# A change to a kernel

A Trainium2 kernel in raw Bass. Each change is traced through the code before it is run; then its result is given, and at the end why.

## The inputs

From the reference program:

~~~python
D_MODEL = 1024
BATCH = 1
SEQ = 256
DEPTH = 1
A_HEADS = 4
A_DK = 128
A_DV = 128
A_W = A_HEADS * A_DK
A_CONV = 4
A_CHUNK = 64
B_CH = 512
B_KERNEL = 31
C_QHEADS = 8
C_KVHEADS = 2
C_HD = 64
C_QW = C_QHEADS * C_HD
C_KW = C_KVHEADS * C_HD
C_WINDOW = 128
REL_BUCKETS = 32
REL_MAX_DIST = 128
N_BRANCH = 3
N_EXPERTS = 32
TOP_K = 4
D_EXPERT = 1024
SWIGLU_LIMIT = 7.0
SWIGLU_ALPHA = 1.702
LN_EPS = 1e-5
RMS_EPS = 1e-6
DEEPNORM_ALPHA = (2 * DEPTH) ** 0.25
DEEPNORM_BETA = (8 * DEPTH) ** -0.25
IN_SPLITS = (A_W, A_W, A_W, A_W, A_HEADS, A_HEADS, 2 * B_CH, C_QW, C_KW, C_KW, N_BRANCH * D_MODEL)
N_IN = sum(IN_SPLITS)
kernel_name = "hybrid_deltanet_conformer_swa_moe"
F32 = jnp.float32
_drawn_inputs = setup_inputs
def setup_inputs(seed: int = 0) -> dict:
    key = jax.random.key(seed)
    ks = jax.random.split(key, 32)
    L, D, E, F = DEPTH, D_MODEL, N_EXPERTS, D_EXPERT
    nrm = lambda i, shape, scale: jax.random.normal(ks[i], shape, F32) * scale
    a_log = jnp.log(jax.random.uniform(ks[5], (L, A_HEADS), F32, 1.0, 16.0))
    dt = jnp.exp(jax.random.uniform(ks[6], (L, A_HEADS), F32, math.log(1e-3), math.log(1e-1)))
    a_dt_bias = dt + jnp.log(-jnp.expm1(-dt))
    return {
        "x": nrm(0, (BATCH, SEQ, D), 1.0),
        "ln_in_g": 1.0 + nrm(1, (D,), 0.02),
        "ln_in_b": nrm(2, (D,), 0.02),
        "rel_bias": nrm(3, (REL_BUCKETS, C_QHEADS), 0.5),
        "w_in": nrm(4, (L, D, N_IN), D ** -0.5),
        "a_conv_w": nrm(7, (L, A_CONV, 3 * A_W), A_CONV ** -0.5),
        "a_log": a_log,
        "a_dt_bias": a_dt_bias,
        "a_norm_g": 1.0 + nrm(8, (L, A_DV), 0.02),
        "w_a_out": nrm(9, (L, A_W, D), A_W ** -0.5 * DEEPNORM_BETA),
        "b_dw_w": nrm(10, (L, B_KERNEL, B_CH), B_KERNEL ** -0.5),
        "b_dw_b": nrm(11, (L, B_CH), 0.02),
        "b_ln_g": 1.0 + nrm(12, (L, B_CH), 0.02),
        "b_ln_b": nrm(13, (L, B_CH), 0.02),
        "w_b_out": nrm(14, (L, B_CH, D), B_CH ** -0.5 * DEEPNORM_BETA),
        "c_sinks": nrm(15, (L, C_QHEADS), 1.0),
        "w_c_out": nrm(16, (L, C_QW, D), C_QW ** -0.5 * DEEPNORM_BETA),
        "w_out": nrm(17, (L, D, D), D ** -0.5 * DEEPNORM_BETA),
        "ln1_g": 1.0 + nrm(18, (L, D), 0.02),
        "ln1_b": nrm(19, (L, D), 0.02),
        "w_router": nrm(20, (L, D, E), D ** -0.5),
        "b_router": nrm(21, (L, E), 0.01),
        "w1": nrm(22, (L, E, D, 2 * F), D ** -0.5),
        "b1": nrm(23, (L, E, 2 * F), 0.02),
        "w2": nrm(24, (L, E, F, D), F ** -0.5 * DEEPNORM_BETA),
        "b2": nrm(25, (L, E, D), 0.02),
        "ln2_g": 1.0 + nrm(26, (L, D), 0.02),
        "ln2_b": nrm(27, (L, D), 0.02),
    }
def setup_inputs(seed=0):
    import zlib
    import numpy as np
    out = dict(_drawn_inputs(seed))
    spreads = {}
    factors = {'rel_bias': 2.75,
     'a_log': 5.309,
     'a_norm_g': 21.361,
     'b_dw_b': 3.35,
     'b_ln_g': 18.666,
     'b_ln_b': 20.588,
     'c_sinks': 8.0,
     'b_router': 6.251,
     'b1': 8.0,
     'b2': 6.452,
     'ln2_g': 7.861,
     'ln2_b': 8.728}
    for name, (base, spread) in spreads.items():
        noise = np.random.default_rng([zlib.crc32(name.encode()), seed]).standard_normal(out[name].shape)
        drawn = base * np.exp(spread * noise) if base else spread * noise
        out[name] = __import__('jax').numpy.asarray(drawn.astype(out[name].dtype))
    for name, factor in factors.items():
        out[name] = (out[name] * factor).astype(out[name].dtype)
    return out
~~~

## The kernel

This version passes the check below. Parts that the changes do not touch are left out, as marked.

~~~python
import math
import numpy as np
import concourse.bass as bass
from concourse import mybir
from contextlib import ExitStack
P = 128
D = 1024
S = 256
DC = D // P
ST = S // P
AH = 4
CH = 64
NB = 4
KB = 31
KA = 4
NE = 32
F = 1024
W1C = 4
NARROW, WIDE = 64, 128
ALPHA = 2.0 ** 0.25
LEVELS = 6
QH, HD = 8, 64
O_AQ, O_AK, O_AV, O_AZ, O_AB, O_BV, O_BG, O_CQ, O_CK, O_G = 0, 512, 1024, 1536, 2048, 2056, 2568, 3080, 3592, 3848
N_IN = 6920
C_ID, C_TRI, C_SUF, C_STR, C_LVL = 0, 128, 256, 384, 512
C_TRI128 = C_LVL + LEVELS * P
C_ONES = C_TRI128 + P
C_IOTA1 = C_ONES + P
C_IOTA0 = C_IOTA1 + P
C_OH = C_IOTA0 + NE
C_I512 = C_OH + 384
C_I128 = C_I512 + P
N_C = C_I128 + P
H_ACW = 0
H_BW = H_ACW + 12 * KA
H_BB = H_BW + NB * KB
H_BG = H_BB + NB
H_BN = H_BG + NB
H_AN = H_BN + NB
N_H = H_AN + 1
R_ALOG, R_DT, R_SINK, R_BR = 0, 4, 8, 16
N_R = R_BR + NE
# ... lines 43 to 66 left out
    seen = (dist >= 0) & (dist < P)
# ... lines 68 to 71 left out
def mixer_jobs():
    jobs = [f"hT{t}{h}" for t in range(ST) for h in range(2)]
    jobs += ["relvec"]
    jobs += ["projBV0", "projBV1", "projBG0", "projBG1", "ab", "CK", "CV"]
    jobs += ["gcol", "grow0", "grow1", "brow0", "brow1"]
    jobs += ["projK0", "projK1", "projQ0", "projQ1", "ssK0", "ssK1", "projV0", "projV1", "projZ0", "ssQ0", "ssQ1"]
    jobs += ["kk0", "kk1", "ktok0", "ktok1", "projZ1", "qk0", "qk1", "vtok0", "vtok1", "projC0", "trT0", "trT1", "projC1"]
    fill = [f"projG{g}{h}" for g in range(6) for h in range(2)]
    attn = []
    for n in range(6):
        attn += [[f"sc{n}"], [f"pt{n}"], [f"pv{n}"]]
    attn = [attn[0], attn[3]] + [x for n in range(6) for x in ([attn[3 * n + 1]] + ([attn[3 * n + 6]] if n < 4 else []) + [attn[3 * n + 2]])]
    for l in range(1, LEVELS):
        jobs += [f"lp{l}0", f"lp{l}1"] + (fill[:1] if l == 3 else [])
        fill = fill[1:] if l == 3 else fill
        if l < LEVELS - 1:
            jobs += [f"lt{l}0", f"lt{l}1"]
        jobs += [f"lu{l}0", f"lu{l}1"] + fill[:1]
        fill = fill[1:]
    jobs += ["wT0", "wT1"]
    k = 0
    for n in range(4):
        jobs += [f"vn{n}"] + fill[:1]
        for x in attn[k:k + 2]:
            jobs += x
        k += 2
        if n == 1:
            jobs += ["bmean"]
        if n == 2:
            jobs += ["bvar"]
        jobs += [f"oT{n}"]
        if n < 3:
            jobs += [f"dS{n}"] + fill[1:2]
        fill = fill[2:]
        for x in attn[k:k + 2]:
            jobs += x
        k += 2
    rest = attn[k:]
    for x, y in zip(rest, ["yB0", "yB1", "yB2", "yB3"] + [None] * len(rest)):
        jobs += x + ([y] if y else [])
    jobs += [y for y in ("yB0", "yB1", "yB2", "yB3") if y not in jobs]
    assert not fill
    jobs += ["rms0", "rms1"]
    jobs += ["yC0", "yC1", "yC2", "yC3", "yA0", "yA1", "yA2", "yA3"]
    jobs += ["mix00", "mix01", "mix10", "mix11"]
    for t in range(ST):
        jobs += [f"h1T{t}0", f"h1T{t}1", f"router{t}"]
    jobs += ["rank", "count", "combT"]
    return jobs
JOBS = mixer_jobs()
BANK = {name: n % 8 for n, name in enumerate(JOBS)}
FILL = {name: n // 8 + 1 for n, name in enumerate(JOBS)}
TILES = ["BV", "BG", "M", "K", "Q", "V", "Z", "C", "G0", "G1", "G2", "G3", "G4", "G5", "WB", "WC", "WA", "WO0", "WO1"]
TILE = {name: n for n, name in enumerate(TILES)}
LAST_JOB = {"BV": "projBV1", "BG": "projBG1", "M": "CV", "K": "projK1", "Q": "projQ1", "V": "projV1", "Z": "projZ1",
            "C": "projC1", "WB": "yB3", "WC": "yC3", "WA": "yA3", "WO0": "mix10", "WO1": "mix11"}
LAST_JOB.update({f"G{g}": f"projG{g}1" for g in range(6)})
NT = len(TILES)
def build(nc, x, lnp, rel, w_in, wa, wb, wc, wo, chan, rows, w_router, w1, b1, w2, b2, cst, out):
    f32, i32, u32 = mybir.dt.float32, mybir.dt.int32, mybir.dt.uint32
    ALU, ACT, AX = mybir.AluOpType, mybir.ActivationFunctionType, mybir.AxisListType
    ctx = ExitStack()
    with ctx:
        def sb(name, shape, dt=f32):
            return ctx.enter_context(nc.sbuf_tensor(name, shape, dt))
        def sem(name):
            return ctx.enter_context(nc.semaphore(name))
        w1s = sb("w1s", [P, W1C, 4096])
        w2s = sb("w2s", [P, 2, 4096])
        consts = sb("consts", [P, N_C])
        chp = sb("chp", [P, N_H])
        rowp = sb("rowp", [P, N_R])
        lngb = sb("lngb", [P, 2, D])
        h = sb("h", [P, ST, D])
        gh = sb("gh", [P, 32, S])
        gates = gh[:, 0:24, :]
        hT = gh[:, 24:32, :]
        w2x = gh[:, :, :].rearrange("p a b -> p (a b)").rearrange("p (q c) -> p q c", q=2)
        arena = sb("arena", [P, 13, 1024])
# ... lines 151 to 154 left out
        def a4(k, n=4):
            return arena[:, k, :].rearrange("p (n c) -> p n c", n=n)
        def w2v(k, n=4):
            return w2s[:, k // 4, (k % 4) * 1024:(k % 4 + 1) * 1024].rearrange("p (n c) -> p n c", n=n)
# ... lines 159 to 177 left out
        bias = w2s[:, 1, 0:2048].rearrange("p (h k) -> p h k", h=8)
        ssc = w2s[:, 1, 2048:3072].rearrange("p (n k) -> p n k", n=2)
        pts = w2s[:, 1, 3072:4096].rearrange("p (n k) -> p n k", n=2)
        wT = at
        oaT = tm
        ocT = kT
        vn = arena[:, 2, 0:512].rearrange("p (n c) -> p n c", n=AH)
# ... lines 185 to 207 left out
        def col(a, b):
            return small[:, a:b]
# ... lines 210 to 232 left out
        rel_d = nc.dram_tensor("relative_vector", (8, P, 384), f32)
        rel_toep = bass.AP(rel_d.ap().tensor, 127, [[383, P], [P * 384, 8], [1, 256]])
        bk = [ctx.enter_context(nc.psum_tensor(f"bank{b}", [P, 512], f32))[:, :] for b in range(8)]
# ... lines 236 to 239 left out
        x_in = [sem(f"x_in{t}") for t in range(ST)]
        params_in, wr_in = sem("params_in"), sem("wr_in")
        ln_in = [sem(f"ln_in{k}") for k in range(3)]
        tile_in = [sem(f"tile_in{k}") for k in range(W1C)]
        w2_in = [[sem(f"w2_in{par}{q}") for q in range(2)] for par in range(2)]
        rel_out, rel_in, store = sem("rel_out"), sem("rel_in"), sem("stored")
        dve_step, act_step, pool_step = sem("dve_step"), sem("act_step"), sem("pool_step")
        names = ("pad_zero relvec_sb ln_used var_ready sd_ready h_ready hT_ready bvin bgate bglu conv_in conv_out silu_done "
                 "sq_ready l2_sd l2_ready beta_ready aa_ready expu g_ready ealog_rd gcs_ready egc_ready eg_ready "
                 "brow_ready dmin dexp dt_ready at_ready qk_ready kb_ready vb_ready mst_ready t_ready u_ready p1_ready "
                 "qd_ready z_ready cq_ready ck_ready cv_ready gates_ready bconv bcent bsq bsd bnorm bsilu wT_ready vn_ready oT_ready st_ready "
# ... lines 251 to 254 left out
        sm = {n: sem(n) for n in names}
        def wait_fill(eng, job):
            eng.wait_ge(filled[BANK[job]], FILL[job])
        block = ctx.enter_context(nc.Block())
        @block.sync
        def _(sp):
            for t in range(ST):
                sp.dma_start(h[:, t, :], x[t * P:(t + 1) * P, :]).then_inc(x_in[t], 16)
            def load_ln(k):
                sp.dma_start(lngb[:, :, :], bass.AP(lnp.tensor, 2 * D * k, [[0, P], [D, 2], [1, D]])).then_inc(ln_in[k], 16)
            load_ln(0)
            sp.dma_start(consts[:, :], cst).then_inc(params_in, 16)
            sp.dma_start(chp[:, :], chan).then_inc(params_in, 16)
            sp.dma_start(rowp[:, :], bass.AP(rows.tensor, 0, [[0, P], [1, N_R]])).then_inc(params_in, 16)
            sp.dma_start(relw[0:32, :], rel).then_inc(params_in, 16)
            def load_tile(name):
                n = TILE[name]
                if n >= W1C:
                    wait_fill(sp, LAST_JOB[TILES[n - W1C]])
                s = n % W1C
                v8 = w1s[:, s, :].rearrange("p (k c) -> p k c", k=DC)
                v4 = w1s[:, s, :].rearrange("p (k c) -> p k c", k=4)
                def cols(a, b):
                    return w_in[:, a:b].rearrange("(k p) c -> p k c", p=P)
                if name == "M":
                    sp.dma_start(v8[:, :, 0:8], cols(O_AB, O_AB + 8)).then_inc(tile_in[s], 16)
                    sp.dma_start(v8[:, :, 128:384], cols(O_CK, O_CK + 256)).then_inc(tile_in[s], 16)
                elif name in ("WA", "WB"):
                    src = wa if name == "WA" else wb
                    sp.dma_start(v4, src.rearrange("(k p) c -> p k c", p=P)).then_inc(tile_in[s], 16)
                elif name == "WC":
                    for g in range(2):
                        sp.dma_start(v4[64 * g:64 * g + 64, :, :],
                                     wc[256 * g:256 * g + 256, :].rearrange("(j c) n -> c j n", c=64)).then_inc(tile_in[s], 16)
                elif name in ("WO0", "WO1"):
                    c = 512 * int(name[2])
                    sp.dma_start(v8, wo[:, c:c + 512].rearrange("(k p) c -> p k c", p=P)).then_inc(tile_in[s], 16)
                elif name == "C":
                    dst = w1s[:, s, :].rearrange("p (k j g c) -> p k g j c", k=DC, j=4, g=2)
                    for k in range(DC):
                        for g in range(2):
                            sp.dma_start(dst[:, k, g], w_in[k * P:(k + 1) * P, O_CQ + 256 * g:O_CQ + 256 * g + 256]
                                         .rearrange("p (j c) -> p j c", j=4)).then_inc(tile_in[s], 16)
                else:
                    base = {"BV": O_BV, "BG": O_BG, "K": O_AK, "Q": O_AQ, "V": O_AV, "Z": O_AZ}.get(name)
                    if base is None:
                        base = O_G + 512 * int(name[1])
                    sp.dma_start(v8, cols(base, base + 512)).then_inc(tile_in[s], 16)
            for n, name in enumerate(TILES):
                load_tile(name)
                if n == 4:
                    sp.wait_ge(sm["relvec_sb"], 1)
                    sp.dma_start(rel_d[:, :, :], relv.rearrange("h (o c) -> h o c", o=1).broadcast_to([8, P, 384])).then_inc(rel_out, 16)
                    sp.wait_ge(rel_out, 16)
                    sp.dma_start(bias, rel_toep).then_inc(rel_in, 16)
            def load_w1(e, j):
                s = (NT + j) % W1C
                src = w1[e, 256 * j:256 * j + 256, :] if isinstance(e, int) else \
                    w1[bass.ds(e, 1), 256 * j:256 * j + 256, :].rearrange("o d c -> (o d) c")
                sp.dma_start(w1s[:, s, :].rearrange("p (k c) -> p k c", k=2), src.rearrange("(k p) c -> p k c", p=P)).then_inc(tile_in[s], 16)
            def load_w2(e, par, q):
                dst = (w2s, w2x)[par][:, q, :].rearrange("p (k c) -> p k c", k=4)
                src = w2[e, 512 * q:512 * q + 512, :] if isinstance(e, int) else \
                    w2[bass.ds(e, 1), 512 * q:512 * q + 512, :].rearrange("o d c -> (o d) c")
                sp.dma_start(dst, src.rearrange("(k p) c -> p k c", p=P)).then_inc(w2_in[par][q], 16)
            sp.wait_ge(sm["mixer_done"], 2)
            load_ln(1)
# ... lines 322 to 324 left out
            for j in range(W1C):
                wait_fill(sp, LAST_JOB[TILES[NT - W1C + j]])
                load_w1(0, j)
            load_w2(0, 0, 0)
            load_w2(0, 0, 1)
            sp.wait_ge(sm["ln_used"], 2)
            load_ln(2)
            sp.wait_ge(sm["mask_ready"], 1)
# ... lines 333 to 335 left out
            def window_before(e):
                return sp.value_load(tab_i[0:1, bass.ds(e + 2 * NE, 1)], min_val=0, max_val=2 * NE)
            def load_first(e):
                last = window_before(e)
                for j in range(W1C):
                    sp.wait_ge(sm["w1_used"], last * 4 + (j + 1))
                    load_w1(e, j)
# ... lines 343 to 352 left out
            for t in range(ST):
                sp.wait_ge(sm["h_ready"], 2 * ST + t + 1)
                sp.dma_start(out[t * P:(t + 1) * P, :], h[:, t, :]).then_inc(store, 16)
            sp.wait_ge(store, 16 * ST)
        @block.gpsimd
        def _(pool):
            pool.wait_ge(params_in, 64)
            pool.wait_ge(sm["at_ready"], 2)
            wait_fill(pool, "vtok1")
            for l in range(1, LEVELS):
                if l > 1:
                    wait_fill(pool, f"lp{l - 1}1")
                m = consts[:, C_LVL + l * P:C_LVL + (l + 1) * P].rearrange("p (o c) -> p o c", o=1).broadcast_to([P, 8, P])
                pool.tensor_tensor(mst, at, m, ALU.mult).then_inc(sm["mst_ready"], 1)
        @block.scalar
        def _(act):
            def drain(job, ins):
                ins.then_inc(drained[BANK[job]], 1)
            def bank(job):
                wait_fill(act, job)
                return bk[BANK[job]]
            n_act = [0]
            def link(ins):
                n_act[0] += 1
                ins.then_inc(act_step, 1)
                act.wait_ge(act_step, n_act[0])
            A = nc.scalar.activation
            act.wait_ge(sm["pad_zero"], 1)
            for t in range(ST):
                act.wait_ge(sm["var_ready"], t + 1)
                A(rstd[:, t:t + 1], mv[:, t, 1:2], ACT.Sqrt, bias=eps5).then_inc(sm["sd_ready"], 1)
            for t in range(ST):
                for hh in range(2):
                    j = f"hT{t}{hh}"
                    link(A(hT[:, 4 * hh:4 * hh + 4, t * P:(t + 1) * P], bank(j).rearrange("p (k c) -> p k c", k=4), ACT.Copy))
                    act.sem_inc(drained[BANK[j]], 1)
                    act.sem_inc(sm["hT_ready"], 1)
            j = "relvec"
            link(A(relv, bank(j)[0:8, 0:384], ACT.Copy))
            act.sem_inc(drained[BANK[j]], 1)
            act.sem_inc(sm["relvec_sb"], 1)
            def proj(job, dst, func=ACT.Copy):
                drain(job, A(dst, bank(job).rearrange("p (n c) -> p n c", n=2), func))
            proj("projBV0", bv[:, 0:2, KB - 1:])
            proj("projBV1", bv[:, 2:4, KB - 1:])
            proj("projBG0", bacc[:, 0:2, :], ACT.Sigmoid)
            j = "projBG1"
            link(A(bacc[:, 2:4, :], bank(j).rearrange("p (n c) -> p n c", n=2), ACT.Sigmoid))
            act.sem_inc(drained[BANK[j]], 1)
            act.sem_inc(sm["bgate"], 1)
            j = "ab"
# ... lines 404 to 429 left out
            def conv_in(x_):
                for hh in range(2):
                    j = f"proj{x_}{hh}"
                    link(A(convin[:, base[x_] + 2 * hh:base[x_] + 2 * hh + 2, KA - 1:], bank(j).rearrange("p (n c) -> p n c", n=2), ACT.Copy))
                    act.sem_inc(drained[BANK[j]], 1)
                act.sem_inc(sm["conv_in"], 1)
            def silu(x_, n):
                act.wait_ge(sm["conv_out"], n)
                link(A(dstT[x_], dstT[x_], ACT.Silu))
                act.sem_inc(sm["silu_done"], 1)
            def l2(x_, n):
                if n > 1:
                    wait_fill(act, "ssK1")
                link(A(sq, dstT[x_], ACT.Square))
                act.sem_inc(sm["sq_ready"], 1)
            def l2_root(x_):
                for hh in range(2):
                    j = f"ss{x_}{hh}"
                    link(A(sq[:, 2 * hh:2 * hh + 2, :], bank(j).rearrange("p (n c) -> p n c", n=2), ACT.Sqrt, bias=eps6))
                    act.sem_inc(drained[BANK[j]], 1)
                act.sem_inc(sm["l2_sd"], 1)
# ... lines 451 to 458 left out
            l2("Q", 2)
            l2_root("Q")
            def gate_z(hh):
                drain(f"projZ{hh}", A(az[:, 2 * hh:2 * hh + 2, :], bank(f"projZ{hh}").rearrange("p (n c) -> p n c", n=2), ACT.Silu))
            gate_z(0)
            silu("V", 3)
            gate_z(1)
            for hh in range(2):
                j = f"projC{hh}"
                link(A(cq[:, 2 * hh:2 * hh + 2, :], bank(j).rearrange("p (n c) -> p n c", n=2), ACT.Copy))
                act.sem_inc(drained[BANK[j]], 1)
            act.sem_inc(sm["cq_ready"], 1)
            def gate(job):
                k = 4 * int(job[5]) + 2 * int(job[6])
                drain(job, A(gates[:, k:k + 2, :], bank(job).rearrange("p (n c) -> p n c", n=2), ACT.Sigmoid))
            def level_p(job):
                t = int(job[3])
                link(A(p1[:, 4 * t:4 * t + 4, :], bank(job).rearrange("p (n c) -> p n c", n=4), ACT.Copy))
                act.sem_inc(drained[BANK[job]], 1)
                act.sem_inc(sm["p1_ready"], 1)
            def w_t(job):
                t = int(job[2])
                link(A(wT[:, 4 * t:4 * t + 4, :], bank(job).rearrange("p (n c) -> p n c", n=4), ACT.Copy, scale=-1.0))
                act.sem_inc(drained[BANK[job]], 1)
                act.sem_inc(sm["wT_ready"], 1)
            def v_new(job):
                r = 64 * (int(job[2]) % 2)
                link(A(vn[r:r + 64, :, :], bank(job)[r:r + 64, :].rearrange("p (n c) -> p n c", n=4), ACT.Copy))
                act.sem_inc(drained[BANK[job]], 1)
                act.sem_inc(sm["vn_ready"], 1)
            def o_t(job):
                n = int(job[2])
                link(A(oaT.rearrange("p a b -> p (a b)").rearrange("p (n c) -> p n c", n=4)[:, :, n * CH:(n + 1) * CH],
                       bank(job)[:, 0:256].rearrange("p (n c) -> p n c", n=4), ACT.Copy))
                act.sem_inc(drained[BANK[job]], 1)
                act.sem_inc(sm["oT_ready"], 1)
            def softmax(n):
                heads, keys = (4, 128) if n < 2 else (2, 256)
                act.wait_ge(sm["ssc_ready"], n + 1)
                for k in range(heads):
                    hd = 4 * n + k if n < 2 else 2 * (n - 2) + k
                    A(ssc[:, n % 2, k * keys:(k + 1) * keys], ssc[:, n % 2, k * keys:(k + 1) * keys], ACT.Exp,
                      bias=mxx[:, n, k:k + 1], accum_out=smx[:, n, k:k + 1])
                    ins = A(esk[:, n, k:k + 1], rowp[:, R_SINK + hd:R_SINK + hd + 1], ACT.Exp, bias=mxx[:, n, k:k + 1])
                ins.then_inc(sm["pexp"], 1)
            def p_t(job):
                n = int(job[2])
                link(A(pts[:, n % 2, :], bank(job), ACT.Copy))
                act.sem_inc(drained[BANK[job]], 1)
                act.sem_inc(sm["pt_ready"], 1)
            def p_v(job):
                n = int(job[2])
                g, j0, nh, q0 = (n, 0, 4, 0) if n < 2 else ((n - 2) // 2, 2 * (n % 2), 2, P)
                r = 64 * g
                link(A(ocT[r:r + 64, j0:j0 + nh, q0:q0 + P], bank(job)[r:r + 64, 0:nh * P].rearrange("p (n c) -> p n c", n=nh), ACT.Copy))
                act.sem_inc(drained[BANK[job]], 1)
                act.sem_inc(sm["oc_ready"], 1)
            def b_var(job):
                drain(job, A(tmpb, bank(job)[:, 0:256], ACT.Sqrt, bias=eps5))
                act.wait_ge(drained[BANK[job]], FILL[job])
                act.sem_inc(sm["bsd"], 1)
                act.wait_ge(sm["bnorm"], 1)
                for c in range(NB):
                    ins = A(bacc[:, c, :], bacc[:, c, :], ACT.Silu, bias=chp[:, H_BN + c:H_BN + c + 1], scale=chp[:, H_BG + c:H_BG + c + 1])
                ins.then_inc(sm["bsilu"], 1)
            def b_square(job):
                act.wait_ge(sm["bcent"], 1)
                A(bv[:, :, 0:S], bacc, ACT.Square).then_inc(sm["bsq"], 1)
# ... lines 527 to 592 left out
        def _(dve):
            V = nc.vector
            n_dve = [0]
            def link(ins):
                n_dve[0] += 1
                ins.then_inc(dve_step, 1)
                dve.wait_ge(dve_step, n_dve[0])
            def signal(ins, *sems):
                link(ins)
                for s in sems:
                    dve.sem_inc(s, 1)
            def bank(job):
                wait_fill(dve, job)
                return bk[BANK[job]]
            def layer_norm(k, t):
                for q in range(2):
                    V.bn_stats(stats[:, t, q, :], h[:, t, 512 * q:512 * q + 512]).then_inc(dve_step, 1)
                    n_dve[0] += 1
                dve.wait_ge(dve_step, n_dve[0])
                V.bn_aggr(mv[:, t, :], stats[:, t, :, :].rearrange("p a b -> p (a b)")).then_inc(sm["var_ready"], 1)
                dve.wait_ge(ln_in[k], 16)
                dve.wait_ge(sm["sd_ready"], ST * k + t + 1)
                link(V.reciprocal(rstd[:, t:t + 1], rstd[:, t:t + 1]))
                link(V.tensor_scalar(h[:, t, :], h[:, t, :], mv[:, t, 0:1], rstd[:, t:t + 1], ALU.subtract, ALU.mult))
                link(V.tensor_tensor(h[:, t, :], h[:, t, :], lngb[:, 0, :], ALU.mult))
                signal(V.tensor_tensor(h[:, t, :], h[:, t, :], lngb[:, 1, :], ALU.add), sm["h_ready"])
                if t == ST - 1:
                    dve.sem_inc(sm["ln_used"], 1)
# ... lines 621 to 625 left out
            for t in range(ST):
                dve.wait_ge(x_in[t], 16)
                layer_norm(0, t)
            signal(V.memset(bv[:, :, 0:KB - 1], 0.0))
            dve.wait_ge(params_in, 64)
            dve.wait_ge(sm["bgate"], 1)
            link(V.tensor_tensor(bv[:, :, KB - 1:], bv[:, :, KB - 1:], bacc, ALU.mult))
            dve.wait_ge(sm["beta_ready"], 1)
# ... lines 634 to 679 left out
                dve.sem_inc(sm["conv_out"], 1)
            def l2(dstT, n, scale):
                dve.wait_ge(sm["l2_sd"], n)
                link(V.reciprocal(sq, sq))
                signal(V.scalar_tensor_tensor(dstT, dstT, scale, sq, ALU.mult, ALU.mult), sm["l2_ready"])
# ... lines 685 to 696 left out
                signal(V.tensor_tensor(at[:, 4 * t:4 * t + 4, :], at[:, 4 * t:4 * t + 4, :], dt_[:, 4 * t:4 * t + 4, :], ALU.mult), sm["at_ready"])
# ... lines 698 to 724 left out
            def conv_b(count):
                for k, c in taps[done[0]:done[0] + count]:
                    w = chp[:, H_BW + c * KB + k:H_BW + c * KB + k + 1]
                    if k == 0:
                        V.tensor_scalar(bacc[:, c, :], bv[:, c, 0:S], w, chp[:, H_BB + c:H_BB + c + 1], ALU.mult, ALU.add).then_inc(sem_conv, 1)
                    else:
                        dve.wait_ge(sem_conv, done[0] - 3)
                        V.scalar_tensor_tensor(bacc[:, c, :], bv[:, c, k:k + S], w, bacc[:, c, :], ALU.mult, ALU.add).then_inc(sem_conv, 1)
                    done[0] += 1
            def level(job, buf, ready):
                t = int(job[3])
                v = buf[:, 4 * t:4 * t + 4, :]
                signal(V.tensor_tensor(v, v, bank(job).rearrange("p (n c) -> p n c", n=4), ALU.subtract), drained[BANK[job]], sm[ready])
# ... lines 738 to 756 left out
            def state(n):
                job = f"dS{n}"
                t, r = n // 2, n % 2
                if n == 0:
                    signal(V.tensor_copy(st, bank(job).rearrange("p (n c) -> p n c", n=4)), drained[BANK[job]], sm["st_ready"])
                    return
                for hh in range(AH):
                    ins = V.scalar_tensor_tensor(st[:, hh, :], st[:, hh, :], eg[:, 4 * t + hh, 64 * r + 63:64 * r + 64],
                                                 bank(job)[:, hh * P:(hh + 1) * P], ALU.mult, ALU.add)
                signal(ins, drained[BANK[job]], sm["st_ready"])
            def merge(br, b, q):
                job = f"y{br}{q}"
                g_ = gates[:, 8 * b + 2 * q:8 * b + 2 * q + 2, :]
                b_ = bank(job).rearrange("p (n c) -> p n c", n=2)
                dst = mxT[:, 2 * q:2 * q + 2, :]
                if br == "B":
                    signal(V.tensor_tensor(dst, b_, g_, ALU.mult), drained[BANK[job]])
                else:
                    signal(V.tensor_tensor(g_, b_, g_, ALU.mult), drained[BANK[job]])
                    signal(V.tensor_tensor(dst, dst, g_, ALU.add), *([sm["mx_ready"]] if br == "A" else []))
# ... lines 777 to 792 left out
                    dve.sem_inc(sm["conv_out"], 1)
# ... lines 794 to 899 left out
        def _(pe):
            mm = nc.tensor.matmul
            def tr(o, i):
                return nc.tensor.transpose(o, i, ident)
            def open_bank(job):
                if FILL[job] > 1:
                    pe.wait_ge(drained[BANK[job]], FILL[job] - 1)
                return bk[BANK[job]]
            def close(job, ins):
                ins.then_inc(filled[BANK[job]], 1)
            seen = {}
            def tile(name):
                n = TILE[name]
                s = n % W1C
                if name not in seen:
                    parts = {"M": 2, "WC": 2, "C": 16}
                    total = sum(parts.get(TILES[m], 1) for m in range(s, n + 1, W1C))
                    pe.wait_ge(tile_in[s], 16 * total)
                    seen[name] = True
                return w1s[:, s, :]
            tile_total = [sum({"M": 2, "WC": 2, "C": 16}.get(TILES[m], 1) for m in range(s, NT, W1C)) for s in range(W1C)]
            def proj(job, name, cols):
                w = tile(name).rearrange("p (k c) -> p k c", k=DC)
                b = open_bank(job)
                for n, c in enumerate(cols):
                    for k in range(DC):
                        ins = mm(b[:, n * S:(n + 1) * S], lhsT=w[:, k, c:c + P], rhs=hT[:, k, :], start=k == 0, stop=k == DC - 1)
                close(job, ins)
            srcT = {"K": kT, "Q": qT}
            level_n = {}
            for job in JOBS:
                if job[:2] == "hT" or job[:3] == "h1T":
                    t, hh = int(job[-2]), int(job[-1])
                    pe.wait_ge(params_in, 64)
                    pe.wait_ge(sm["h_ready"], t + 1 + (ST if job[1] == "1" else 0))
                    b = open_bank(job)
                    for k in range(4):
                        ins = tr(b[:, k * P:(k + 1) * P], h[:, t, (4 * hh + k) * P:(4 * hh + k + 1) * P])
                    close(job, ins)
                elif job == "relvec":
                    pe.wait_ge(sm["pad_zero"], 1)
                    close(job, mm(open_bank(job)[0:8, 0:384], lhsT=relw[:, :], rhs=consts[0:33, C_OH:C_OH + 384], start=True, stop=True))
                    pe.wait_ge(sm["hT_ready"], 4)
                elif job[:4] == "proj":
                    x_ = job[4:-1]
                    name = {"BV": "BV", "BG": "BG", "K": "K", "Q": "Q", "V": "V", "Z": "Z", "C": "C"}.get(x_, x_)
                    c0 = 256 * int(job[-1])
                    proj(job, name, (c0, c0 + P))
                elif job == "ab":
                    w = tile("M").rearrange("p (k c) -> p k c", k=DC)
                    b = open_bank(job)
                    for t in range(ST):
                        for k in range(DC):
                            ins = mm(b[:, 8 * t:8 * t + 8], lhsT=hT[:, k, t * P:(t + 1) * P], rhs=w[:, k, 0:8], start=k == 0, stop=k == DC - 1)
                    close(job, ins)
                elif job == "CK":
                    proj(job, "M", (P,))
                elif job == "CV":
                    w = tile("M").rearrange("p (k c) -> p k c", k=DC)
                    b = open_bank(job)
                    for t in range(ST):
                        for k in range(DC):
                            ins = mm(b[:, P * t:P * t + P], lhsT=hT[:, k, t * P:(t + 1) * P], rhs=w[:, k, 2 * P:3 * P], start=k == 0, stop=k == DC - 1)
                    close(job, ins)
                elif job == "gcol":
                    pe.wait_ge(sm["g_ready"], 1)
# ... lines 966 to 990 left out
                elif job[1:4] == "tok":
                    t = int(job[4])
                    if job[0] == "v":
                        pe.wait_ge(sm["silu_done"], 3)
                    b = open_bank(job)
                    for hh in range(AH):
# ... lines 997 to 1162 left out
            def scatter(last=False):
                for t in range(ST):
                    for k in range(2):
                        ins = mm(acc[t][k][:, :], lhsT=ptw[:, t, :], rhs=ys[:, 512 * k:512 * k + 512], start=False, stop=last, skip_group_check=True)
                return ins
            def turn_weights(g, bank_):
                for t in range(ST):
                    ins = tr(bank_[:, t * P:(t + 1) * P], pw[:, t, :])
                ins.then_inc(sm["pt_filled"], 1)
# ... lines 1172 to 1246 left out
def kernel(**inputs):
# ... lines 1248 to 1267 left out
    args = [nc.dram_tensor(k, v.shape, _mybir.dt.from_np(v.dtype), kind="ExternalInput").ap() for k, v in arrays.items()]
    args.append(nc.dram_tensor("out_dram", (S, D), _mybir.dt.float32, kind="ExternalOutput").ap())
# ... lines 1270 to 1273 left out
~~~

## The check

Each version is built for the chip and then run in the instruction-level simulator with its race detector on. The run must end, and the outputs must be finite and agree with the reference within bounds. A version can fail by a data race, a semaphore race, a deadlock, NaN or inf, wrong values, a read of memory that it has not written, or a refusal by the build. The simulator fills memory that was never written with NaN and refuses most reads of bytes that still belong to an earlier tile.

## Change 1, to the kernel above

~~~diff
--- before.py
+++ after.py
@@ -121,11 +121,12 @@
 JOBS = mixer_jobs()
 BANK = {name: n % 8 for n, name in enumerate(JOBS)}
 FILL = {name: n // 8 + 1 for n, name in enumerate(JOBS)}
-TILES = ["BV", "BG", "M", "K", "Q", "V", "Z", "C", "G0", "G1", "G2", "G3", "G4", "G5", "WB", "WC", "WA", "WO0", "WO1"]
+PROJ = [name for name in JOBS if name.startswith("proj")]
+RAW, SPLIT = 3, 2
+PARTS = {"projC0": 4, "projC1": 4}
+TILES = ["WB", "WC", "WA", "WO0", "WO1"]
 TILE = {name: n for n, name in enumerate(TILES)}
-LAST_JOB = {"BV": "projBV1", "BG": "projBG1", "M": "CV", "K": "projK1", "Q": "projQ1", "V": "projV1", "Z": "projZ1",
-            "C": "projC1", "WB": "yB3", "WC": "yC3", "WA": "yA3", "WO0": "mix10", "WO1": "mix11"}
-LAST_JOB.update({f"G{g}": f"projG{g}1" for g in range(6)})
+LAST_JOB = {"WB": "yB3", "WC": "yC3", "WA": "yA3", "WO0": "mix10", "WO1": "mix11"}
 NT = len(TILES)
 def build(nc, x, lnp, rel, w_in, wa, wb, wc, wo, chan, rows, w_router, w1, b1, w2, b2, cst, out):
     f32, i32, u32 = mybir.dt.float32, mybir.dt.int32, mybir.dt.uint32
@@ -136,6 +137,12 @@
             return ctx.enter_context(nc.sbuf_tensor(name, shape, dt))
         def sem(name):
             return ctx.enter_context(nc.semaphore(name))
+        f32r = mybir.dt.float32r
+        with nc.sbuf_tensor("raw_w", [P, RAW, 2048], f32) as raw_w, \
+                nc.sbuf_tensor("hT_lo", [P, DC, S], f32r) as hT_lo, \
+                nc.sbuf_tensor("w_hi", [P, SPLIT, DC, 256], f32r) as w_hi, \
+                nc.sbuf_tensor("w_lo", [P, SPLIT, DC, 256], f32r) as w_lo:
+            pass
         w1s = sb("w1s", [P, W1C, 4096])
         w2s = sb("w2s", [P, 2, 4096])
         consts = sb("consts", [P, N_C])
@@ -143,6 +150,8 @@
         rowp = sb("rowp", [P, N_R])
         lngb = sb("lngb", [P, 2, D])
         h = sb("h", [P, ST, D])
+        with nc.sbuf_tensor("below_hT", [P, 24, S], f32), nc.sbuf_tensor("hT_hi", [P, DC, S], f32r) as hT_hi:
+            pass
         gh = sb("gh", [P, 32, S])
         gates = gh[:, 0:24, :]
         hT = gh[:, 24:32, :]
@@ -178,6 +187,8 @@
         bias = w2s[:, 1, 0:2048].rearrange("p (h k) -> p h k", h=8)
         ssc = w2s[:, 1, 2048:3072].rearrange("p (n k) -> p n k", n=2)
         pts = w2s[:, 1, 3072:4096].rearrange("p (n k) -> p n k", n=2)
+        hT0 = arena[:, 11:13, :].rearrange("p a b -> p (a b)").rearrange("p (k c) -> p k c", k=DC)
+        wM = arena[:, 7:11, :].rearrange("p a b -> p (a b)").rearrange("p (k c) -> p k c", k=DC)
         wT = at
         oaT = tm
         ocT = kT
@@ -240,11 +251,13 @@
         x_in = [sem(f"x_in{t}") for t in range(ST)]
         params_in, wr_in = sem("params_in"), sem("wr_in")
         ln_in = [sem(f"ln_in{k}") for k in range(3)]
+        raw_in = [sem(f"raw_in{k}") for k in range(RAW)]
+        m_in = sem("m_tile_in")
         tile_in = [sem(f"tile_in{k}") for k in range(W1C)]
         w2_in = [[sem(f"w2_in{par}{q}") for q in range(2)] for par in range(2)]
         rel_out, rel_in, store = sem("rel_out"), sem("rel_in"), sem("stored")
         dve_step, act_step, pool_step = sem("dve_step"), sem("act_step"), sem("pool_step")
-        names = ("pad_zero relvec_sb ln_used var_ready sd_ready h_ready hT_ready bvin bgate bglu conv_in conv_out silu_done "
+        names = ("hT0_ready hT_split hi_ready lo_ready pad_zero relvec_sb ln_used var_ready sd_ready h_ready hT_ready bvin bgate bglu conv_in conv_out silu_done "
                  "sq_ready l2_sd l2_ready beta_ready aa_ready expu g_ready ealog_rd gcs_ready egc_ready eg_ready "
                  "brow_ready dmin dexp dt_ready at_ready qk_ready kb_ready vb_ready mst_ready t_ready u_ready p1_ready "
                  "qd_ready z_ready cq_ready ck_ready cv_ready gates_ready bconv bcent bsq bsd bnorm bsilu wT_ready vn_ready oT_ready st_ready "
@@ -267,46 +280,57 @@
             sp.dma_start(chp[:, :], chan).then_inc(params_in, 16)
             sp.dma_start(rowp[:, :], bass.AP(rows.tensor, 0, [[0, P], [1, N_R]])).then_inc(params_in, 16)
             sp.dma_start(relw[0:32, :], rel).then_inc(params_in, 16)
+            def cols(a, b):
+                return w_in[:, a:b].rearrange("(k p) c -> p k c", p=P)
+            def load_half(n):
+                name = PROJ[n][4:-1]
+                if n >= RAW:
+                    sp.wait_ge(sm["lo_ready"], n - RAW + 1)
+                dst = raw_w[:, n % RAW, :].rearrange("p (k c) -> p k c", k=DC)
+                hh = int(PROJ[n][-1])
+                if name == "C":
+                    for j in range(2):
+                        for g in range(2):
+                            a = O_CQ + 256 * g + 64 * (2 * hh + j)
+                            sp.dma_start(dst[:, :, 128 * j + 64 * g:128 * j + 64 * g + 64], cols(a, a + 64)).then_inc(raw_in[n % RAW], 16)
+                else:
+                    base = {"BV": O_BV, "BG": O_BG, "K": O_AK, "Q": O_AQ, "V": O_AV, "Z": O_AZ}.get(name)
+                    if base is None:
+                        base = O_G + 512 * int(name[1])
+                    sp.dma_start(dst, cols(base + 256 * hh, base + 256 * hh + 256)).then_inc(raw_in[n % RAW], 16)
             def load_tile(name):
                 n = TILE[name]
-                if n >= W1C:
+                if name == "WB":
+                    sp.wait_ge(sm["lo_ready"], len(PROJ))
+                elif n < W1C:
+                    wait_fill(sp, PROJ[-1])
+                else:
                     wait_fill(sp, LAST_JOB[TILES[n - W1C]])
                 s = n % W1C
                 v8 = w1s[:, s, :].rearrange("p (k c) -> p k c", k=DC)
                 v4 = w1s[:, s, :].rearrange("p (k c) -> p k c", k=4)
-                def cols(a, b):
-                    return w_in[:, a:b].rearrange("(k p) c -> p k c", p=P)
-                if name == "M":
-                    sp.dma_start(v8[:, :, 0:8], cols(O_AB, O_AB + 8)).then_inc(tile_in[s], 16)
-                    sp.dma_start(v8[:, :, 128:384], cols(O_CK, O_CK + 256)).then_inc(tile_in[s], 16)
-                elif name in ("WA", "WB"):
+                if name in ("WA", "WB"):
                     src = wa if name == "WA" else wb
                     sp.dma_start(v4, src.rearrange("(k p) c -> p k c", p=P)).then_inc(tile_in[s], 16)
                 elif name == "WC":
                     for g in range(2):
                         sp.dma_start(v4[64 * g:64 * g + 64, :, :],
                                      wc[256 * g:256 * g + 256, :].rearrange("(j c) n -> c j n", c=64)).then_inc(tile_in[s], 16)
-                elif name in ("WO0", "WO1"):
+                else:
                     c = 512 * int(name[2])
                     sp.dma_start(v8, wo[:, c:c + 512].rearrange("(k p) c -> p k c", p=P)).then_inc(tile_in[s], 16)
-                elif name == "C":
-                    dst = w1s[:, s, :].rearrange("p (k j g c) -> p k g j c", k=DC, j=4, g=2)
-                    for k in range(DC):
-                        for g in range(2):
-                            sp.dma_start(dst[:, k, g], w_in[k * P:(k + 1) * P, O_CQ + 256 * g:O_CQ + 256 * g + 256]
-                                         .rearrange("p (j c) -> p j c", j=4)).then_inc(tile_in[s], 16)
-                else:
-                    base = {"BV": O_BV, "BG": O_BG, "K": O_AK, "Q": O_AQ, "V": O_AV, "Z": O_AZ}.get(name)
-                    if base is None:
-                        base = O_G + 512 * int(name[1])
-                    sp.dma_start(v8, cols(base, base + 512)).then_inc(tile_in[s], 16)
-            for n, name in enumerate(TILES):
-                load_tile(name)
-                if n == 4:
+            for n in range(len(PROJ)):
+                load_half(n)
+                if n == 2:
+                    sp.dma_start(wM[:, :, 0:8], cols(O_AB, O_AB + 8)).then_inc(m_in, 16)
+                    sp.dma_start(wM[:, :, 128:384], cols(O_CK, O_CK + 256)).then_inc(m_in, 16)
+                if n == 6:
                     sp.wait_ge(sm["relvec_sb"], 1)
                     sp.dma_start(rel_d[:, :, :], relv.rearrange("h (o c) -> h o c", o=1).broadcast_to([8, P, 384])).then_inc(rel_out, 16)
                     sp.wait_ge(rel_out, 16)
                     sp.dma_start(bias, rel_toep).then_inc(rel_in, 16)
+            for name in TILES:
+                load_tile(name)
             def load_w1(e, j):
                 s = (NT + j) % W1C
                 src = w1[e, 256 * j:256 * j + 256, :] if isinstance(e, int) else \
@@ -356,14 +380,28 @@
             sp.wait_ge(store, 16 * ST)
         @block.gpsimd
         def _(pool):
-            pool.wait_ge(params_in, 64)
-            pool.wait_ge(sm["at_ready"], 2)
-            wait_fill(pool, "vtok1")
-            for l in range(1, LEVELS):
+            def low(n):
+                pool.wait_ge(sm["hi_ready"], n + 1)
+                pool.tensor_tensor(w_lo[:, n % SPLIT, :, :], raw_w[:, n % RAW, :].rearrange("p (k c) -> p k c", k=DC),
+                                   w_hi[:, n % SPLIT, :, :], ALU.subtract).then_inc(sm["lo_ready"], 1)
+            def level(l):
                 if l > 1:
                     wait_fill(pool, f"lp{l - 1}1")
+                else:
+                    pool.wait_ge(params_in, 64)
+                    pool.wait_ge(sm["at_ready"], 2)
+                    wait_fill(pool, "vtok1")
                 m = consts[:, C_LVL + l * P:C_LVL + (l + 1) * P].rearrange("p (o c) -> p o c", o=1).broadcast_to([P, 8, P])
                 pool.tensor_tensor(mst, at, m, ALU.mult).then_inc(sm["mst_ready"], 1)
+            for n in range(SPLIT):
+                low(n)
+            for job in JOBS:
+                if job == "projC1":
+                    level(1)
+                if job in PROJ[:-SPLIT]:
+                    low(PROJ.index(job) + SPLIT)
+                if job[:2] == "lp" and job[3] == "1" and int(job[2]) + 1 < LEVELS:
+                    level(int(job[2]) + 1)
         @block.scalar
         def _(act):
             def drain(job, ins):
@@ -372,6 +410,16 @@
                 wait_fill(act, job)
                 return bk[BANK[job]]
             n_act = [0]
+            def high(n):
+                loads = sum(PARTS.get(PROJ[m], 1) for m in range(n % RAW, n + 1, RAW))
+                act.wait_ge(raw_in[n % RAW], 16 * loads)
+                if n >= SPLIT:
+                    wait_fill(act, PROJ[n - SPLIT])
+                nc.scalar.activation(w_hi[:, n % SPLIT, :, :], raw_w[:, n % RAW, :].rearrange("p (k c) -> p k c", k=DC),
+                                     ACT.Copy).then_inc(sm["hi_ready"], 1)
+            def next_high(job):
+                if PROJ.index(job) + SPLIT < len(PROJ):
+                    high(PROJ.index(job) + SPLIT)
             def link(ins):
                 n_act[0] += 1
                 ins.then_inc(act_step, 1)
@@ -381,22 +429,33 @@
             for t in range(ST):
                 act.wait_ge(sm["var_ready"], t + 1)
                 A(rstd[:, t:t + 1], mv[:, t, 1:2], ACT.Sqrt, bias=eps5).then_inc(sm["sd_ready"], 1)
+            high(0)
             for t in range(ST):
                 for hh in range(2):
                     j = f"hT{t}{hh}"
-                    link(A(hT[:, 4 * hh:4 * hh + 4, t * P:(t + 1) * P], bank(j).rearrange("p (k c) -> p k c", k=4), ACT.Copy))
+                    b_ = bank(j).rearrange("p (k c) -> p k c", k=4)
+                    A(hT_hi[:, 4 * hh:4 * hh + 4, t * P:(t + 1) * P], b_, ACT.Copy).then_inc(sm["hT_ready"], 1)
+                    if t == ST - 1 and hh == 0:
+                        high(1)
+            for t in range(ST):
+                for hh in range(2):
+                    j = f"hT{t}{hh}"
+                    act.wait_ge(sm["hT_split"], 2 * t + hh + 1)
+                    link(A(hT0[:, 4 * hh:4 * hh + 4, t * P:(t + 1) * P], bank(j).rearrange("p (k c) -> p k c", k=4), ACT.Copy))
                     act.sem_inc(drained[BANK[j]], 1)
-                    act.sem_inc(sm["hT_ready"], 1)
+            act.sem_inc(sm["hT0_ready"], 1)
             j = "relvec"
             link(A(relv, bank(j)[0:8, 0:384], ACT.Copy))
             act.sem_inc(drained[BANK[j]], 1)
             act.sem_inc(sm["relvec_sb"], 1)
             def proj(job, dst, func=ACT.Copy):
+                next_high(job)
                 drain(job, A(dst, bank(job).rearrange("p (n c) -> p n c", n=2), func))
             proj("projBV0", bv[:, 0:2, KB - 1:])
             proj("projBV1", bv[:, 2:4, KB - 1:])
             proj("projBG0", bacc[:, 0:2, :], ACT.Sigmoid)
             j = "projBG1"
+            next_high(j)
             link(A(bacc[:, 2:4, :], bank(j).rearrange("p (n c) -> p n c", n=2), ACT.Sigmoid))
             act.sem_inc(drained[BANK[j]], 1)
             act.sem_inc(sm["bgate"], 1)
@@ -430,6 +489,7 @@
             def conv_in(x_):
                 for hh in range(2):
                     j = f"proj{x_}{hh}"
+                    next_high(j)
                     link(A(convin[:, base[x_] + 2 * hh:base[x_] + 2 * hh + 2, KA - 1:], bank(j).rearrange("p (n c) -> p n c", n=2), ACT.Copy))
                     act.sem_inc(drained[BANK[j]], 1)
                 act.sem_inc(sm["conv_in"], 1)
@@ -459,16 +519,19 @@
             l2("Q", 2)
             l2_root("Q")
             def gate_z(hh):
+                next_high(f"projZ{hh}")
                 drain(f"projZ{hh}", A(az[:, 2 * hh:2 * hh + 2, :], bank(f"projZ{hh}").rearrange("p (n c) -> p n c", n=2), ACT.Silu))
             gate_z(0)
             silu("V", 3)
             gate_z(1)
             for hh in range(2):
                 j = f"projC{hh}"
+                next_high(j)
                 link(A(cq[:, 2 * hh:2 * hh + 2, :], bank(j).rearrange("p (n c) -> p n c", n=2), ACT.Copy))
                 act.sem_inc(drained[BANK[j]], 1)
             act.sem_inc(sm["cq_ready"], 1)
             def gate(job):
+                next_high(job)
                 k = 4 * int(job[5]) + 2 * int(job[6])
                 drain(job, A(gates[:, k:k + 2, :], bank(job).rearrange("p (n c) -> p n c", n=2), ACT.Sigmoid))
             def level_p(job):
@@ -626,6 +689,11 @@
             for t in range(ST):
                 dve.wait_ge(x_in[t], 16)
                 layer_norm(0, t)
+            for t in range(ST):
+                for hh in range(2):
+                    dve.wait_ge(sm["hT_ready"], 2 * t + hh + 1)
+                    V.tensor_tensor(hT_lo[:, 4 * hh:4 * hh + 4, t * P:(t + 1) * P], bank(f"hT{t}{hh}").rearrange("p (k c) -> p k c", k=4),
+                                    hT_hi[:, 4 * hh:4 * hh + 4, t * P:(t + 1) * P], ALU.subtract).then_inc(sm["hT_split"], 1)
             signal(V.memset(bv[:, :, 0:KB - 1], 0.0))
             dve.wait_ge(params_in, 64)
             dve.wait_ge(sm["bgate"], 1)
@@ -907,23 +975,25 @@
                 return bk[BANK[job]]
             def close(job, ins):
                 ins.then_inc(filled[BANK[job]], 1)
-            seen = {}
             def tile(name):
-                n = TILE[name]
-                s = n % W1C
-                if name not in seen:
-                    parts = {"M": 2, "WC": 2, "C": 16}
-                    total = sum(parts.get(TILES[m], 1) for m in range(s, n + 1, W1C))
-                    pe.wait_ge(tile_in[s], 16 * total)
-                    seen[name] = True
+                s = TILE[name] % W1C
+                pe.wait_ge(tile_in[s], 16 * sum(2 if m == "WC" else 1 for m in TILES[s:TILE[name] + 1:W1C]))
                 return w1s[:, s, :]
-            tile_total = [sum({"M": 2, "WC": 2, "C": 16}.get(TILES[m], 1) for m in range(s, NT, W1C)) for s in range(W1C)]
-            def proj(job, name, cols):
-                w = tile(name).rearrange("p (k c) -> p k c", k=DC)
+            tile_total = [sum(2 if m == "WC" else 1 for m in TILES[s::W1C]) for s in range(W1C)]
+            def proj(job):
+                n = PROJ.index(job)
+                pe.wait_ge(sm["lo_ready"], n + 1)
+                if n == 0:
+                    pe.wait_ge(sm["hT_split"], 4)
                 b = open_bank(job)
-                for n, c in enumerate(cols):
+                hi, lo = w_hi[:, n % SPLIT, :, :], w_lo[:, n % SPLIT, :, :]
+                hi, lo = (v.rearrange("p k (j c) -> p k j c", j=2) for v in (hi, lo))
+                for j in range(2):
                     for k in range(DC):
-                        ins = mm(b[:, n * S:(n + 1) * S], lhsT=w[:, k, c:c + P], rhs=hT[:, k, :], start=k == 0, stop=k == DC - 1)
+                        o = b[:, j * S:(j + 1) * S]
+                        mm(o, lhsT=hi[:, k, j], rhs=hT_hi[:, k, :], start=k == 0, stop=False)
+                        mm(o, lhsT=hi[:, k, j], rhs=hT_lo[:, k, :], start=False, stop=False)
+                        ins = mm(o, lhsT=lo[:, k, j], rhs=hT_hi[:, k, :], start=False, stop=k == DC - 1)
                 close(job, ins)
             srcT = {"K": kT, "Q": qT}
             level_n = {}
@@ -939,27 +1009,26 @@
                 elif job == "relvec":
                     pe.wait_ge(sm["pad_zero"], 1)
                     close(job, mm(open_bank(job)[0:8, 0:384], lhsT=relw[:, :], rhs=consts[0:33, C_OH:C_OH + 384], start=True, stop=True))
-                    pe.wait_ge(sm["hT_ready"], 4)
                 elif job[:4] == "proj":
-                    x_ = job[4:-1]
-                    name = {"BV": "BV", "BG": "BG", "K": "K", "Q": "Q", "V": "V", "Z": "Z", "C": "C"}.get(x_, x_)
-                    c0 = 256 * int(job[-1])
-                    proj(job, name, (c0, c0 + P))
+                    proj(job)
                 elif job == "ab":
-                    w = tile("M").rearrange("p (k c) -> p k c", k=DC)
+                    pe.wait_ge(m_in, 32)
+                    pe.wait_ge(sm["hT0_ready"], 1)
                     b = open_bank(job)
                     for t in range(ST):
                         for k in range(DC):
-                            ins = mm(b[:, 8 * t:8 * t + 8], lhsT=hT[:, k, t * P:(t + 1) * P], rhs=w[:, k, 0:8], start=k == 0, stop=k == DC - 1)
+                            ins = mm(b[:, 8 * t:8 * t + 8], lhsT=hT0[:, k, t * P:(t + 1) * P], rhs=wM[:, k, 0:8], start=k == 0, stop=k == DC - 1)
                     close(job, ins)
                 elif job == "CK":
-                    proj(job, "M", (P,))
+                    b = open_bank(job)
+                    for k in range(DC):
+                        ins = mm(b[:, 0:S], lhsT=wM[:, k, P:2 * P], rhs=hT0[:, k, :], start=k == 0, stop=k == DC - 1)
+                    close(job, ins)
                 elif job == "CV":
-                    w = tile("M").rearrange("p (k c) -> p k c", k=DC)
                     b = open_bank(job)
                     for t in range(ST):
                         for k in range(DC):
-                            ins = mm(b[:, P * t:P * t + P], lhsT=hT[:, k, t * P:(t + 1) * P], rhs=w[:, k, 2 * P:3 * P], start=k == 0, stop=k == DC - 1)
+                            ins = mm(b[:, P * t:P * t + P], lhsT=hT0[:, k, t * P:(t + 1) * P], rhs=wM[:, k, 2 * P:3 * P], start=k == 0, stop=k == DC - 1)
                     close(job, ins)
                 elif job == "gcol":
                     pe.wait_ge(sm["g_ready"], 1)
~~~

### Trace

1. The diff, hunk by hunk.
- Constants: PROJ holds 26 half projections (14 named, 12 gates); RAW=3, SPLIT=2; TILES shrinks to five, NT=5.
- Allocation: `raw_w`, `hT_lo`, `w_hi`, `w_lo` are allocated and freed before `w1s`; `below_hT`, `hT_hi` before `gh`.
- Views `hT0` (arena rows 11:13) and `wM` (rows 7:11); new semaphores `raw_in[3]`, `m_in`, `hT0_ready`, `hT_split`, `hi_ready`, `lo_ready`.
- SP: `load_half`, wM loads at n==2, bias at n==6, new waits in `load_tile`.
- Pool: `low(n)` interleaved with `level(l)`.
- ACT: `high(n)`, `hT_hi` copies, `hT0` copies, `next_high` before each projection drain.
- DVE: `hT_lo` = bank − `hT_hi`.
- PE: three float32r matmuls per k; ab, CK, CV read `wM` and `hT0`; the `hT_ready` wait is dropped.

2. Overlay in bytes per partition, if freed space is reused from the same base. `raw_w` 3×2048×4 = 24576 at 0; `hT_lo` 8192 at 24576; `w_hi` 16384 at 32768; `w_lo` 16384 at 49152; total 65536 = `w1s`. Slots are 16384 each: slot 0 (WB) covers raw 0 and 1; slot 1 (WC) covers raw 2 and `hT_lo`; slot 2 is `w_hi`; slot 3 is `w_lo`. `hT_hi` sits 24×256×4 = 24576 into `gh`, exactly the old `hT`. No net SBUF growth.

3. Are the overlays ordered? WB waits `lo_ready` ≥ 26; each `low(n)` follows `high(n)` through `hi_ready`, so every raw read is done. WC, WA, WO0 use `wait_fill(sp, PROJ[-1])`, projG51, the last reader of `hT_lo`, `w_hi`, `w_lo`; the Trainium skill, "TensorE: Matmul & The Clock Gate", states that matmuls start and end in program order, so earlier projections are covered. WO1 takes slot 0 after yB3. `load_w1`: j=0 goes to slot (5+0)%4=1 after `TILES[1]`=WC's yC3; j=3 goes to slot 0 after mix11. Slots match.

4. Raw ring. `load_half(3)` waits `lo_ready` ≥ 1, `load_half(25)` waits ≥ 23, freeing slot 1 from n=22. Indices: BV0..BG1 0–3, K 4–5, Q 6–7, V 8–9, Z 10–11, C0 12, C1 13. `high(12)`: m=0,3,6,9,12 gives 4+4=8 loads, wait 128. `high(16)`: m=1,4,7,10,13,16 gives 9, wait 144. Load n+3 cannot issue before `low(n)`, so no later DMA fills the count early. C layout: column 128j+64g holds head 4g+2hh+j, as the old `(k j g c)` view did.

5. Split ring. `high(n)` overwrites `w_hi[n%2]` after `wait_fill(act, PROJ[n-2])`; that job waited `lo_ready` ≥ n−1, so Pool's read of the old contents is finished too. `low(n)` overwrites `w_lo[n%2]` after `hi_ready` ≥ n+1, which carries the same fill. PE waits `lo_ready` ≥ n+1. That ring holds.

6. hT banks 0–3. ACT reads the bank into `hT_hi` and increments `hT_ready` on the instruction; DVE waits 2t+hh+1, reads, increments `hT_split`; ACT waits that count before the `hT0` copy, and only then raises `drained`. The two engines never share a bank at once. DVE's op has one PSUM input, which is legal. PE's n==0 wait on `hT_split` ≥ 4 covers both halves; `hT0_ready` at "ab" covers CK and CV.

7. Start-up cycle? ACT `high(0)` needs only `raw_in[0]`; loads 0–2 have no waits. ACT's Sqrt for t=1 precedes `high(0)`, so DVE finishes both layer norms before its `hT_ready` waits. SP at n==6 waits `relvec_sb` after `lo_ready` ≥ 4; `high(3)` comes after the relvec copy on ACT. Nothing circular.

8. Pool order around the levels: low(12) at Z0, low(13) at Z1, low(14) at C0, level(1), low(15) at C1, level(2) at lp11, low(16) at G00. level(1) needs `at_ready` ≥ 2 and vtok1, both earlier in JOBS than projC1, which needs from Pool only `lo_ready` ≥ 14. projG01 needs low(15), which follows level(1) directly. On ACT, `high(16)` comes at gate(G00) after lu1x; PE reaches G10 only after lp31. low(16) precedes level(3) on Pool; lp30 needs level(3), hence G00 filled and load 16 (`lo_ready` ≥ 14); both lie earlier. No cycle there.

9. SP tail: load 25 waits `lo_ready` ≥ 23; WB waits 26; yB0 lies after all fills (`assert not fill`), at vn3 taking G51. ACT `high(25)` comes at gate(G41). No printed job before G51 needs a tile. The `high` order must follow PROJ order; conv_in calls for K, Q, V lie in lines 451–458, which are left out. The printed part gives Z0, Z1, C0, C1 in order. silu("V") before `high(13)` needs nothing from C1.

10. PSUM groups. Column half j=1 starts with `start=k == 0` after j=0 has finished its 24 matmuls. The Trainium skill, "PSUM — Partial Sum Buffer", says the first flag clears bits over the bank and leaves data; j=0's sum is complete by then and survives.

11. Operand legality. float32r is written by ACT, DVE and Pool, never by DMA; raw loads are f32 to f32 on SP, so no cast on HWDGE. Pool touches only SBUF. Both matmul operands are float32r, N=256. Whether Pool may write a float32r output or read one as input, the Trainium skill does not say; a refusal there is possible and no printed line settles it. Numerically hi·hi + hi·lo + lo·hi drops only lo·lo.

12. `wM` and `hT0` in the arena. Only columns 0:8 and 128:384 are written; reads are 0:8, 128:256, 256:384, after `m_in` ≥ 32. These rows now hold live data from the start until CV closes. Which names own rows 7–12 is in left-out lines. Printed early writers: `bv` pad memset, `bv` drains, `bacc` drains, `relv`. The memset on `bv` has no wait tied to the wM DMA, and the BV/BG drains precede "ab"; should `bv`, `bacc` or `relv` lie in rows 7–12, a race follows. A later ACT writer, `convin` for K, waits on fills after CV. The printed lines show no overlap.

13. Moved bias DMA: it follows `lo_ready` ≥ 4, writes `w2s[:, 1, 0:2048]`, and is signalled on `rel_in` as before; the relative place, before the Q tile's second half, is close to the old one. `gh` reuse as `w2x` and any later writes under the name `hT` come after `h_ready` of the second norm, far behind G51. `mst` writes keep their waits in `level`.

14. Weighing. No printed wait is missing and no count disagrees. Possible faults, in order of meeting: a build refusal of float32r operands or of freed tensors used later; the simulator refusing reads across the overlaid names; an arena overlap for `wM`/`hT0` in unseen lines. None is shown. The riskiest new access is the WC load over raw 2 and `hT_lo`, closed by `wait_fill(sp, PROJ[-1])`. The forecast is a pass, with moderate confidence.

Verdict before the run: it passes the check (chance of passing: 57 in 100).

### Result

The version passed the check.

## Why change 1 passed

A near version failed with a data race:

~~~text
PsumBankConflict: PSUM bank conflict (core 0): Activation READ(bank0) and the earlier DVE READ(bank0) both use PSUM bank 0, partitions 0-31, and nothing orders them: the earlier instruction is DVE instruction #20 and engine Activation is only synchronized with DVE instructions through #19.
Prior Instruction I-1234 : DVE TensorTensor wait:S[bank_filled0]>=1 out=[dt.float32r@hT_lo_set:[[2048, 128], [256, 4], [1, 128]]] in=[dt.float32@bank0_set:[[512, 128], [1, 512]], dt.float32r@hT_hi_set:[[2048, 128], [256, 4], [1, 128]]] op=AluOpType.subtract  update:S[hT_split]++1
[cut]
~~~

From that version to this one:

~~~diff
--- before.py
+++ after.py
@@ -441,4 +441,5 @@
                 for hh in range(2):
                     j = f"hT{t}{hh}"
+                    act.wait_ge(sm["hT_split"], 2 * t + hh + 1)
                     link(A(hT0[:, 4 * hh:4 * hh + 4, t * P:(t + 1) * P], bank(j).rearrange("p (k c) -> p k c", k=4), ACT.Copy))
                     act.sem_inc(drained[BANK[j]], 1)
~~~

The change gives each hT bank three readers where there was one: the ACT copy into `hT_hi`, the DVE subtract into `hT_lo`, and the ACT copy into `hT0`. The deciding rule is in the Trainium skill, "PSUM — Partial Sum Buffer": two engines may not touch one bank and quadrant at once, reads against reads included. The message applies the same rule.

Two waits chain the readers. `dve.wait_ge(sm["hT_ready"], 2 * t + hh + 1)` puts the subtract after the first copy. `act.wait_ge(sm["hT_split"], 2 * t + hh + 1)` puts the `hT0` copy after the subtract, with counts 1 to 4 for banks 0 to 3; `drained` rises only after that copy.

The near version lacks the second wait. `bank(j)` waits only on `filled`, already met, so an ACT read of bank 0 is unordered against I-1234, the TensorTensor with `out=hT_lo_set` that updates `hT_split`: ACT is synchronized through DVE #19 and the subtract is #20. The ACT instruction is cut from the message; it is likely the `hT0` copy for hT00, since the first copy precedes the subtract through `hT_ready`. In the old kernel the single `hT` copy was the only printed reader, so no such wait was needed. How the chip treats float32r written by Pool: not run.

The trace in hindsight. Step 6 decided it: it named the `hT_split` wait whose absence fails the near version. The order in step 8 holds: Pool issues `low(PROJ.index(job) + SPLIT)`, so Z0 (index 10) gives 12, Z1 gives 13, C0 gives 14, C1 gives 15. The slip is in step 9: "vn3 taking G51". Six fills go in the levels, and vn0, dS0, vn1, dS1, vn2, dS2 take the other six, so G51 follows dS2; the conclusion survives. Steps 9 and 12 rested on left-out lines, step 2 on a guess about reuse of freed space. The pass settles the build, overlay and arena doubts for the simulator only.

To carry over. When a change adds a second engine as reader of a PSUM bank, list every reader in order and check that each hand-over between engines, including the return to the first engine, is covered by a wait; a wait on the bank's fill orders a reader against the matmul, not against the other readers of that fill.
